# Start-up loads, the first PLE half-projection, warm-up count and the first retention slot

A Trainium2 kernel in Tile, reviewed for correctness before it was run.

## The reference

~~~python
import math
import jax, jax.numpy as jnp
from jax import lax
import numpy as np
D_MODEL = 1024
BATCH = 1
SEQ = 512
DEPTH = 2
GRID_W = 64
NA_HEADS = 8
NA_HEAD_DIM = 64
NA_WIN_ROWS = 8
NA_WIN_COLS = 16
NA_W = NA_HEADS * NA_HEAD_DIM
RET_HEADS = 4
RET_QK_DIM = 128
RET_V_DIM = 256
RET_CHUNK = 128
RET_QK_W = RET_HEADS * RET_QK_DIM
RET_V_W = RET_HEADS * RET_V_DIM
ROPE_BASE = 10000.0
IN_SIZES = (NA_W, NA_W, NA_W, RET_QK_W, RET_QK_W, RET_V_W, RET_V_W, D_MODEL, D_MODEL)
IN_SPLITS = tuple(int(s) for s in np.cumsum(IN_SIZES)[:-1])
D_IN = int(sum(IN_SIZES))
D_FF = 2816
CONV_W = 3
PLE_DIM = 256
LN_EPS = 1e-5
GN_EPS = 1e-6
DEEPNORM_ALPHA = (2.0 * DEPTH) ** 0.25
DEEPNORM_BETA = (8.0 * DEPTH) ** -0.25
kernel_name = "hybrid_na2d_retention_deepnorm_encoder"
def layer_norm(x, g, b):
    xf = x.astype(jnp.float32)
    mu = jnp.mean(xf, axis=-1, keepdims=True)
    var = jnp.mean(jnp.square(xf - mu), axis=-1, keepdims=True)
    y = (xf - mu) * lax.rsqrt(var + LN_EPS) * g.astype(jnp.float32) + b.astype(jnp.float32)
    return y.astype(x.dtype)
def rotary(x, pos):
    half = x.shape[-1] // 2
    inv = ROPE_BASE ** (-jnp.arange(half, dtype=jnp.float32) / half)
    ang = pos[:, None] * inv[None, :]
    cos, sin = jnp.cos(ang), jnp.sin(ang)
    x1, x2 = x[..., :half].astype(jnp.float32), x[..., half:].astype(jnp.float32)
    return jnp.concatenate([x1 * cos - x2 * sin, x2 * cos + x1 * sin], axis=-1).astype(x.dtype)
def neighbourhood_attention(q, k, v, rpb):
    B, T, H, dh = q.shape
    rows = T // GRID_W
    wr = min(NA_WIN_ROWS, rows)
    scale = dh ** -0.5
    q_g = q.reshape(B, rows, GRID_W, H, dh).transpose(1, 0, 3, 2, 4)
    k_g = k.reshape(B, rows, GRID_W, H, dh).transpose(0, 3, 1, 2, 4)
    v_g = v.reshape(B, rows, GRID_W, H, dh).transpose(0, 3, 1, 2, 4)
    cols = np.arange(GRID_W)
    col_start = np.clip(cols - NA_WIN_COLS // 2, 0, GRID_W - NA_WIN_COLS)
    col_idx = col_start[:, None] + np.arange(NA_WIN_COLS)[None, :]
    col_off = col_idx - cols[:, None] + (NA_WIN_COLS - 1)
    def row_step(args):
        r, q_row = args
        rs = jnp.clip(r - wr // 2, 0, rows - wr)
        k_rows = lax.dynamic_slice_in_dim(k_g, rs, wr, axis=2)
        v_rows = lax.dynamic_slice_in_dim(v_g, rs, wr, axis=2)
        k_win = jnp.take(k_rows, col_idx, axis=3)
        v_win = jnp.take(v_rows, col_idx, axis=3)
        s = jnp.einsum('bhcd,bhrckd->bhcrk', q_row, k_win).astype(jnp.float32) * scale
        row_off = rs + jnp.arange(wr) - r + (NA_WIN_ROWS - 1)
        bias = jnp.take(rpb[:, row_off], col_off, axis=2)
        s = s + bias.transpose(0, 2, 1, 3)[None].astype(jnp.float32)
        pr = jax.nn.softmax(s.reshape(B, H, GRID_W, wr * NA_WIN_COLS), axis=-1)
        pr = pr.reshape(B, H, GRID_W, wr, NA_WIN_COLS).astype(v.dtype)
        return jnp.einsum('bhcrk,bhrckd->bhcd', pr, v_win)
    out = lax.map(row_step, (jnp.arange(rows), q_g))
    return out.transpose(1, 0, 3, 2, 4).reshape(B, T, H * dh)
def retention_dir(q, k, v, gamma, include_diag):
    B, H, T, dk = q.shape
    dv = v.shape[-1]
    C = RET_CHUNK
    n = T // C
    qc = q.reshape(B, H, n, C, dk)
    kc = k.reshape(B, H, n, C, dk)
    vc = v.reshape(B, H, n, C, dv)
    log_g = jnp.log(gamma)
    i = np.arange(C)
    diff = i[:, None] - i[None, :]
    mask = (diff >= 0) if include_diag else (diff > 0)
    dpos = np.maximum(diff, 0).astype(np.float32)
    decay_in = jnp.where(mask[None], jnp.exp(log_g[:, None, None] * dpos[None]), 0.0)
    s = jnp.einsum('bhnid,bhnjd->bhnij', qc, kc) * decay_in[None, :, None]
    inner = jnp.einsum('bhnij,bhnje->bhnie', s, vc)
    zeta = jnp.exp(log_g[:, None] * (C - 1 - i).astype(np.float32))
    xi = jnp.exp(log_g[:, None] * (i + 1).astype(np.float32))
    chunk_decay = jnp.exp(log_g * C)
    kv = jnp.einsum('bhnjd,bhnje->nbhde', kc * zeta[None, :, None, :, None], vc)
    def body(S, kv_c):
        return S * chunk_decay[None, :, None, None] + kv_c, S
    S0 = jnp.zeros((B, H, dk, dv), kv.dtype)
    _, S_prev = lax.scan(body, S0, kv)
    cross = jnp.einsum('bhnid,nbhde->bhnie', qc, S_prev) * xi[None, :, None, :, None]
    return (inner + cross).reshape(B, H, T, dv)
def bidirectional_retention(q, k, v, g, decay_f, decay_b):
    B, T, H, dk = q.shape
    pos = jnp.arange(T, dtype=jnp.float32)
    qh = rotary(q.transpose(0, 2, 1, 3), pos)
    kh = rotary(k.transpose(0, 2, 1, 3), pos) * (dk ** -0.5)
    vh = v.reshape(B, T, H, RET_V_DIM).transpose(0, 2, 1, 3)
    gam_f = jax.nn.sigmoid(decay_f.astype(jnp.float32))
    gam_b = jax.nn.sigmoid(decay_b.astype(jnp.float32))
    fwd = retention_dir(qh, kh, vh, gam_f, True)
    bwd = jnp.flip(retention_dir(jnp.flip(qh, 2), jnp.flip(kh, 2), jnp.flip(vh, 2), gam_b, False), 2)
    o = (fwd + bwd).astype(jnp.float32)
    mu = jnp.mean(o, axis=-1, keepdims=True)
    var = jnp.mean(jnp.square(o - mu), axis=-1, keepdims=True)
    o = ((o - mu) * lax.rsqrt(var + GN_EPS)).astype(v.dtype)
    o = o.transpose(0, 2, 1, 3).reshape(B, T, H * RET_V_DIM)
    return jax.nn.silu(g) * o
def conv_glu_ffn(x, w_up, conv_w, conv_b, w_down):
    h = x @ w_up
    hp = jnp.pad(h, ((0, 0), (1, 1), (0, 0)))
    h = hp[:, :-2] * conv_w[0] + hp[:, 1:-1] * conv_w[1] + hp[:, 2:] * conv_w[2] + conv_b
    a, b = jnp.split(h, 2, axis=-1)
    return (jax.nn.gelu(a) * b) @ w_down
def setup_inputs(seed: int = 0) -> dict:
    key = jax.random.key(seed)
    ks = jax.random.split(key, 20)
    f32 = jnp.float32
    nrm = lambda k, shape: jax.random.normal(k, shape, f32)
    beta = DEEPNORM_BETA
    col_scale = np.ones((D_IN,), np.float32)
    col_scale[2 * NA_W:3 * NA_W] = beta
    v0 = 3 * NA_W + 2 * RET_QK_W
    col_scale[v0:v0 + RET_V_W] = beta
    gam = 1.0 - 2.0 ** (-5.0 - np.arange(RET_HEADS))
    base_logit = jnp.asarray(np.log(gam / (1.0 - gam)), f32)
    return {
        "x": nrm(ks[0], (BATCH, SEQ, D_MODEL)),
        "p": nrm(ks[1], (DEPTH, BATCH, SEQ, PLE_DIM)),
        "w_in": nrm(ks[2], (DEPTH, D_MODEL, D_IN)) * (D_MODEL ** -0.5) * jnp.asarray(col_scale),
        "na_rpb": 0.02 * nrm(ks[3], (DEPTH, NA_HEADS, 2 * NA_WIN_ROWS - 1, 2 * NA_WIN_COLS - 1)),
        "ret_decay_f": base_logit + 0.01 * nrm(ks[4], (DEPTH, RET_HEADS)),
        "ret_decay_b": base_logit + 0.01 * nrm(ks[5], (DEPTH, RET_HEADS)),
        "w_branch_a": nrm(ks[6], (DEPTH, NA_W, D_MODEL)) * (NA_W ** -0.5) * beta,
        "w_branch_b": nrm(ks[7], (DEPTH, RET_V_W, D_MODEL)) * (RET_V_W ** -0.5) * beta,
        "w_out": nrm(ks[8], (DEPTH, D_MODEL, D_MODEL)) * (D_MODEL ** -0.5) * beta,
        "ln1_g": 1.0 + 0.02 * nrm(ks[9], (DEPTH, D_MODEL)),
        "ln1_b": 0.02 * nrm(ks[10], (DEPTH, D_MODEL)),
        "w_up": nrm(ks[11], (DEPTH, D_MODEL, 2 * D_FF)) * (D_MODEL ** -0.5) * beta,
        "conv_w": nrm(ks[12], (DEPTH, CONV_W, 2 * D_FF)) * (CONV_W ** -0.5),
        "conv_b": 0.02 * nrm(ks[13], (DEPTH, 2 * D_FF)),
        "w_down": nrm(ks[14], (DEPTH, D_FF, D_MODEL)) * (D_FF ** -0.5) * beta,
        "w_ple_gate": nrm(ks[15], (DEPTH, D_MODEL, D_MODEL)) * (D_MODEL ** -0.5),
        "w_ple_proj": nrm(ks[16], (DEPTH, PLE_DIM, D_MODEL)) * (PLE_DIM ** -0.5) * beta,
        "ln2_g": 1.0 + 0.02 * nrm(ks[17], (DEPTH, D_MODEL)),
        "ln2_b": 0.02 * nrm(ks[18], (DEPTH, D_MODEL)),
    }
def reference(x, p, w_in, na_rpb, ret_decay_f, ret_decay_b, w_branch_a, w_branch_b, w_out,
              ln1_g, ln1_b, w_up, conv_w, conv_b, w_down, w_ple_gate, w_ple_proj, ln2_g, ln2_b):
    B, T, _ = x.shape
    for i in range(DEPTH):
        proj = x @ w_in[i]
        q_na, k_na, v_na, q_r, k_r, v_r, g_r, gate_a, gate_b = jnp.split(proj, IN_SPLITS, axis=-1)
        ya = neighbourhood_attention(q_na.reshape(B, T, NA_HEADS, NA_HEAD_DIM),
                                     k_na.reshape(B, T, NA_HEADS, NA_HEAD_DIM),
                                     v_na.reshape(B, T, NA_HEADS, NA_HEAD_DIM), na_rpb[i])
        yb = bidirectional_retention(q_r.reshape(B, T, RET_HEADS, RET_QK_DIM),
                                     k_r.reshape(B, T, RET_HEADS, RET_QK_DIM),
                                     v_r, g_r, ret_decay_f[i], ret_decay_b[i])
        merged = jax.nn.sigmoid(gate_a) * (ya @ w_branch_a[i]) + jax.nn.sigmoid(gate_b) * (yb @ w_branch_b[i])
        y = merged @ w_out[i]
        x = layer_norm(DEEPNORM_ALPHA * x + y, ln1_g[i], ln1_b[i])
        ffn = conv_glu_ffn(x, w_up[i], conv_w[i], conv_b[i], w_down[i])
        ple = jax.nn.sigmoid(x @ w_ple_gate[i]) * (p[i] @ w_ple_proj[i])
        x = layer_norm(DEEPNORM_ALPHA * x + ffn + ple, ln2_g[i], ln2_b[i])
    return x
_drawn_inputs = setup_inputs
def setup_inputs(seed=0):
    import zlib
    import numpy as np
    out = dict(_drawn_inputs(seed))
    spreads = {}
    factors = {'na_rpb': 54.139,
     'ret_decay_f': 22.664,
     'ret_decay_b': 22.888,
     'w_branch_a': 5.787,
     'conv_b': 8.0}
    for name, (base, spread) in spreads.items():
        noise = np.random.default_rng([zlib.crc32(name.encode()), seed]).standard_normal(out[name].shape)
        drawn = base * np.exp(spread * noise) if base else spread * noise
        out[name] = __import__('jax').numpy.asarray(drawn.astype(out[name].dtype))
    for name, factor in factors.items():
        out[name] = (out[name] * factor).astype(out[name].dtype)
    return out
~~~

## The kernel before

This version passed the check below.

Parts that the change does not touch are left out, as marked.

~~~python
import math
import numpy as np
import concourse.bass as bass
import concourse.tile as tile
from concourse import mybir
F32 = mybir.dt.float32
F32R = mybir.dt.float32r
AF = mybir.ActivationFunctionType
ALU = mybir.AluOpType
AX = mybir.AxisListType
P = 128
D = 1024
T = 512
DEPTH = 2
NCH = 148
DFF = 2816
NF = DFF // P
LN_EPS = 1e-5
GN_EPS = 1e-6
ALPHA = (2.0 * DEPTH) ** 0.25
RPB_PAD = 16
RPB_N = 8 * 15 * 31
N_UNIT = 27
N_RAW = 3
N_W = 3
N_TMP = 6
N_WARM = 9
UP0, DN0 = 82, 126
SEGS = (3, 4, 4)
LOOK = 3
HELD = {3: ("a", "c"), 4: ("c",)}
XT_HELD = (("t3",), ("t3", "t4"))
DEEP = 5
FILL = ("q1", "k1", "ga4", "nq0", "nk0", "q2", "ga5", "k2", "ga6", "nq1", "nk1", "q3", "ga7", "k3", "nq2", "nk2",
        "nq3", "nk3", "vn")
RET_AT = (1, 5, 9, 15)
NA_AT = (17, 19, 21, 23, 25, 27, 30, 32)
ORD = ('vector', 'scalar', 'tensor', 'gpsimd', 'sync')
RESIDENT = {(l, c) for l in range(DEPTH) for c in range(68, 72)}
VG0 = ("p0", "p1", "0a", "0c", "1a", "1c", "ga0", "0t1", "ga1", "0t2", "ga2", "0d", "0t3", "1t1", "0t4", "ga3", "1t2", "q0", "1d", "1t3", "k0", "1t4")
VG1 = ("0a", "0c", "1a", "1c", "ga0", "0t1", "ga1", "0t2", "ga2", "0d", "0t3", "1t1", "0t4", "ga3", "1t2", "q0", "1d", "1t3", "k0", "1t4")
VG = (VG0, VG1)
XN_AT = 6
PG = ("a", "c", "up", "t1", "up", "t2", "up", "d", "up", "t3", "up", "t4")
PG_HELD = ("t1", "t2", "t3", "t4")
PG_EARLY = "a"
PG_DEEP = 5
RES_DMA = (0, 1)
TR_AT = ("c",)
S_AT = ("up0", "t1", "t2", "up1")
A_DEEP = (4, 5, 5)
BOUND = ("p0", "t4a", "tr", "t4b", "p1")
VG_DEEP = 3
VG_EARLY = "d"
VG_HELD = (("0t1", "1t1", "0t2", "1t3", "0c", "1t2"), ("0a", "0c", "0t1", "1t1", "1t3", "1t2"))
def _ap(t, off, dims):
    return bass.AP(t.tensor, t.offset + off, [list(t.ap[0])] + [list(d) for d in dims])
class _Ordered:
    on = set()
    def __init__(self, tc, eng, name):
        self.tc, self.eng, self.name = tc, eng, name
    def __getattr__(self, op):
        f = getattr(self.eng, op)
        if self.name not in _Ordered.on:
            return f
        def g(*a, **k):
            r = f(*a, **k)
            self.tc.keep_in_program_order(r)
            return r
        return g
class _Engines:
    def __init__(self, tc):
        for n in ("vector", "scalar", "tensor", "gpsimd", "sync"):
            setattr(self, n, _Ordered(tc, getattr(tc.nc, n), n))
def _f(a):
    return a.bitcast(F32)
def trunk(tc, wpack, x_nat, x_tr, p_tr, rpb, decay, ln_par, ln_col, conv, cos_t, sin_t, dist, xi_d, zd, mask, ident_d, out):
# ... lines 78 to 80 left out
    with ExitStack() as es:
        pool = lambda name, bufs, **k: es.enter_context(tc.tile_pool(name=name, bufs=bufs, **k))
        cp = pool("const", 1)
        up = pool("unit", N_UNIT)
        xp = pool("xt", 1)
        rp = pool("raw", N_RAW)
        wp = pool("wsplit", N_W)
# ... lines 88 to 96 left out
        def unit_r(s):
            return up.tile([P, 2, 512], F32R, tag="u", name=nm(s))
        def unit_f(s, shape=(P, 1024)):
            return up.tile(list(shape), F32, tag="u", name=nm(s))
        def tmp(s, n=512):
            return tp.tile([P, n], F32, tag="t", name=nm(s))
        def bank(s):
            return pp.tile([P, 512], F32, tag="b", name=nm(s))
        def small(s, n):
            return sp.tile([P, n], F32, tag=f"s{n}", name=nm(s))
        ident = cp.tile([P, P], F32, name="ident")
        dist_sb = cp.tile([P, 384], F32, name="dist_sb")
        xi_sb = cp.tile([P, 512], F32, name="xi_sb")
        zd_sb = cp.tile([P, 4], F32, name="zd_sb")
        mask_sb = cp.tile([P, 512], F32, name="mask_sb")
        cos_sb = cp.tile([P, 512], F32, name="cos_sb")
        sin_sb = cp.tile([P, 512], F32, name="sin_sb")
        mhalf = cp.tile([P, 8], F32, name="mhalf")
        nc.gpsimd.memset(mhalf, -0.5)
        def split(hi, lo, src):
            nc.scalar.copy(hi, src)
            nc.vector.tensor_sub(lo, src, _f(hi))
        class Item:
            def __init__(self, kind, src, width, pool=None, plus=None, own=None):
# ... lines 121 to 123 left out
        def block_items(pos, held, early):
            out = []
            prev = {}
            for kind, src, plus in (("a", "a", None), ("c", "c", None), ("t1", None, "b"), ("t2", None, "d"),
                                    ("d", "d", None), ("t3", "b", "d"), ("t4", None, "c")):
                for j in range(2):
                    at = lambda q: None if q is None else pos[q, j]
                    it = Item(kind, at(src), pos["a", j][3], plus=at(plus), own=kind in ("a", "t3"), pool=held.get(kind))
                    if kind in ("a", "t1", "t2", "t4"):
                        if j in prev:
# ... lines 134 to 139 left out
        def down_items(l, s):
            cb, n = DN0 + 2 * sum(SEGS[:s]), SEGS[s]
            pos = {}
            if n == 4:
                for i, q in enumerate("acbd"):
                    for j in range(2):
                        pos[q, j] = (l, cb + 2 * i + j, 0, 1024)
            else:
                for i, q in enumerate("acbd"):
                    pos[q, 0] = (l, cb + i, 0, 1024)
                    pos[q, 1] = (l, cb + 4 + i // 2, 512 * (i % 2), 512)
            held = {k: up for k in HELD[n]}
            if s == len(SEGS) - 1:
# ... lines 153 to 188 left out
        class Stream:
# ... lines 190 to 220 left out
            def fetch(self, it, part=None):
                l, c, o, w = it.src
                if it.raw is None:
                    if it.own:
                        it.raw = up.tile([P, 1024], F32, tag="u", name=nm("raw" + it.kind))
                    else:
                        it.raw = rp.tile([P, 1024], F32, tag="raw", name=nm("raw"))
                cs = slice(0, w) if part is None else slice(part * 512, (part + 1) * 512)
                nc.sync.dma_start(it.raw[:, cs], wpack[l, c][:, o + cs.start:o + cs.stop])
                if it.plus is not None:
                    self.add(it)
            def load(self, n, part=None):
                while self.nload < min(n, len(self.seq)):
                    it = self.seq[self.nload]
# ... lines 235 to 241 left out
            def prep(self, n, part=None):
                while self.nprep < min(n, len(self.seq)):
# ... lines 244 to 246 left out
                    if it.hl is None:
                        if it.pool is xp:
                            if self.xw is None:
                                self.xw = [xp.tile([P, 8, 2, 512], F32R, tag="xt", name=nm("xw")), 0]
                            it.hl = tuple(self.xw[0][:, self.xw[1] + i].rearrange("p a b -> p (a b)") for i in range(2))
                            self.xw[1] += 2
                        else:
                            pl, th, tl = (up, "u", "u") if it.pool is not None else (wp, "hi", "lo")
                            it.hl = (pl.tile([P, 1024], F32R, tag=th, name=nm("hi")), pl.tile([P, 1024], F32R, tag=tl, name=nm("lo")))
                    hi, lo = it.hl
                    cs = slice(0, it.width) if part is None else slice(part * 512, (part + 1) * 512)
                    split(hi[:, cs], lo[:, cs], it.raw[:, cs])
                    if part == 0:
                        return
                    if it.nxt is not None:
                        it.nxt.raw = it.raw
                        if it.nxt.kind == "t1" and it.nxt.block in self.late:
# ... lines 264 to 267 left out
                    self.nprep += 1
            def get(self, ahead=None):
                if ahead is None:
                    n, room = self.nget + 1, N_W - (self.seq[self.nget].pool is None)
                    while n < min(len(self.seq), self.nget + 1 + self.deep):
                        it = self.seq[n]
                        if it.pool is None:
# ... lines 275 to 281 left out
                else:
                    self.prep(self.nget + 1 + ahead)
                self.load(self.nprep + LOOK)
                it = self.seq[self.nget]
                w, it.hl = it.hl, None
                self.nget += 1
                return w
        ws = Stream()
        def mm3(ps, lh, ll, rh, rl, start, stop, more=False):
            nc.tensor.matmul(ps, lh, rh, start=start, stop=False, skip_group_check=more)
            nc.tensor.matmul(ps, lh, rl, start=False, stop=False, skip_group_check=more)
            nc.tensor.matmul(ps, ll, rh, start=False, stop=stop, skip_group_check=more)
        def gemm_t(xs, nk=8, wt=None, off=0):
            hi, lo = ws.get() if wt is None else wt
            ps = bank("gt")
            for k in range(nk):
                c = slice(off + k * P, off + (k + 1) * P)
                xh, xl = xs(k)
                mm3(ps, hi[:, c], lo[:, c], xh, xl, k == 0, k == nk - 1)
            return ps
        def gn_part(ps, lh, w, c, t, nchunk):
            hi, lo = w
            for kk in range(2):
                k = 2 * c + kk
                r = slice(kk * 512, (kk + 1) * 512)
                mm3(ps, lh(k, 0, t), lh(k, 1, t), hi[:, r], lo[:, r], k == 0, k == 2 * nchunk - 1)
        def gemm_n(lh, nchunk, pss, upto=None, post=None, ahead=lambda c: None):
            pss += [bank("gn") for _ in range(4)]
            for c in range(nchunk if upto is None else upto):
                w = ws.get(ahead(c))
                for t in range(4):
                    gn_part(pss[t], lh, w, c, t, nchunk)
                    if post is not None and c == nchunk - 1:
                        post(t, pss[t])
                yield
        def gemm_n_tok(lh, nchunk, pss, first):
            w = [ws.get(ahead=nchunk - 1 - c) for c in range(first, nchunk)]
            for t in range(4):
                if t >= len(pss):
                    pss.append(bank("gn"))
                for c in range(first, nchunk):
                    gn_part(pss[t], lh, w[c - first], c, t, nchunk)
                yield t
        def drain(g):
            for _ in g:
                pass
        def rstd_of(var, eps, n):
# ... lines 329 to 332 left out
            return r
        def to_xt(xt, z, t):
            for h in range(2):
                ps = bank("tr")
                for k in range(4):
                    nc.tensor.transpose(ps[:, k * P:(k + 1) * P], z[:, (4 * h + k) * P:(4 * h + k + 1) * P], ident)
                s3 = ps.rearrange("p (k c) -> p k c", c=P)
                split(xt[:, 4 * h:4 * h + 4, 0, t * P:(t + 1) * P], xt[:, 4 * h:4 * h + 4, 1, t * P:(t + 1) * P], s3)
        def ln_consts(l, which):
            g = unit_f("lng")
            b = unit_f("lnb")
            nc.sync.dma_start(g, ln_par[l, 2 * which:2 * which + 1, :].to_broadcast([P, D]))
            nc.sync.dma_start(b, ln_par[l, 2 * which + 1:2 * which + 2, :].to_broadcast([P, D]))
            return g, b
        def ln_tile(z, st, g, b, parts):
            mv = small("mv", 2)
            nc.vector.bn_aggr(mv, st)
            r = rstd_of(mv[:, 1:2], LN_EPS, 1)
            nc.vector.scalar_tensor_tensor(z, z, mv[:, 0:1], g, op0=ALU.subtract, op1=ALU.mult)
            for i in range(parts):
                c = slice(i * D // parts, (i + 1) * D // parts)
                nc.vector.scalar_tensor_tensor(z[:, c], z[:, c], r, b[:, c], op0=ALU.mult, op1=ALU.add)
        def proj_ln(lh, nchunk, z, add, g, b, done, follow):
            st = [sp.tile([P, 2, 6], F32, tag="bn", name=nm("bn")) for _ in range(4)]
            def half(t, cb, ps):
                zz = z[t][:, cb * 512:(cb + 1) * 512]
                add(zz, ps)
                nc.vector.bn_stats(st[t][:, cb, :], zz)
            n1 = nchunk - 4
            deep = 4 + follow
            drain(gemm_n(lh, nchunk, [], post=lambda t, ps: half(t, 0, ps), ahead=lambda c: max(2, deep - 2 * (nchunk + n1 - 1 - c))))
            pss = []
            drain(gemm_n(lh, nchunk, pss, upto=n1, ahead=lambda c: max(2, deep - 2 * (n1 - 1 - c))))
            for t in gemm_n_tok(lh, nchunk, pss, nchunk - 4):
                half(t, 1, pss[t])
                ln_tile(z[t], st[t], g, b, 2 if t == 3 else 1)
                if t:
                    done(t - 1)
        warm = tp.tile([P, 512], mybir.dt.bfloat16, tag="t", name="warm")
        nc.vector.memset(warm, 0.0)
        wps = bank("warm")
        for _ in range(N_WARM):
            nc.tensor.matmul(wps, warm[:, :P], warm, start=True, stop=True)
        xt = xp.tile([P, 8, 2, 512], F32R, tag="xt", name="xt_0")
        xf = {}
        def x_load(h, q, kp, part=slice(0, 2)):
            if (h, kp) not in xf:
                xf[h, kp] = unit_f("xf", (P, 2, 2, 256))
            nc.sync.dma_start(xf[h, kp][:, part, q, :], x_tr[h, q, kp][:, part, :])
        def x_split(h, q, kp, part=slice(0, 2)):
            ts, k0 = slice(h * 256, (h + 1) * 256), 4 * q + 2 * kp
            r = slice(k0 + part.start, k0 + part.stop)
            split(xt[:, r, 0, ts], xt[:, r, 1, ts], xf[h, kp][:, part, q, :])
        _Ordered.on = set(ORD)
        ws.late = {0: [], 1: []}
        pst = unit_f("pst")
        for i in range(2):
            nc.sync.dma_start(pst[:, i * 512:(i + 1) * 512], p_tr[0][:, i * 512:(i + 1) * 512])
            ws.load(1, part=i)
        ws.load(2)
        ptr = {0: [unit_r("ptr") for _ in range(2)]}
        for q in range(2):
            for kp in range(2):
                x_load(0, q, kp)
                ws.load(min(5, 3 + 2 * q + kp))
        for q in range(2):
            for kp in range(2):
                x_load(1, q, kp)
        for i in range(2):
            split(ptr[0][i][:, 0, :], ptr[0][i][:, 1, :], pst[:, i * 512:(i + 1) * 512])
            ws.prep(1, part=i)
        def first_half():
            for q in range(2):
                for kp in range(2):
                    x_split(0, q, kp)
                yield
        def second_half():
            ws.load(10)
            ws.load(11)
            nc.sync.dma_start(mask_sb, mask)
            nc.sync.dma_start(dl, decay.to_broadcast([P, NDL]))
            nc.sync.dma_start(zd_sb, zd)
            nc.sync.dma_start(cos_sb, cos_t)
            nc.sync.dma_start(sin_sb, sin_t)
            nc.sync.dma_start(xi_sb, xi_d.to_broadcast([P, 512]))
            nc.sync.dma_start(dist_sb, dist)
            nc.sync.dma_start(ident, ident_d)
            yield
            for q in range(2):
                for kp in range(2):
                    x_split(1, q, kp)
            yield
            yield from decay_logs()
            yield
        NDL = DEPTH * 8
        lgs = cp.tile([P, NDL], F32, name="lgs")
        dl = cp.tile([P, NDL], F32, name="dl_0")
        nlg = cp.tile([P, NDL], F32, name="nlg")
        zeta = cp.tile([P, DEPTH * 4, 4], F32, name="zeta")
        def decay_logs():
            e, den, s2, acc = (cp.tile([P, NDL], F32, name=f"dl_{i}") for i in range(1, 5))
            nc.vector.tensor_scalar_mul(e, dl, -1.0)
            nc.vector.tensor_tensor(e, e, dl, ALU.min)
            nc.scalar.activation(e, e, AF.Exp)
            yield
            nc.vector.tensor_scalar_add(den, e, 2.0)
            nc.vector.reciprocal(den, den)
            nc.vector.tensor_mul(e, e, den)
            nc.vector.tensor_mul(s2, e, e)
            nc.vector.memset(acc, 1.0 / 21.0)
            for d in range(19, 0, -2):
                nc.vector.tensor_mul(acc, acc, s2)
                nc.vector.tensor_scalar_add(acc, acc, 1.0 / d)
            nc.vector.scalar_tensor_tensor(acc, e, 2.0, acc, op0=ALU.mult, op1=ALU.mult)
            nc.vector.tensor_scalar_min(dl, dl, 0.0)
            nc.vector.tensor_sub(lgs, dl, acc)
            nc.vector.tensor_scalar_mul(nlg, lgs, -1.0)
            for l in range(DEPTH):
                for h in range(4):
                    for d in range(2):
                        i = 8 * l + 4 * d + h
                        nc.vector.tensor_scalar_mul(zeta[:, 4 * l + h, 2 * d:2 * d + 2], zd_sb[:, 2 * d:2 * d + 2], lgs[:, i:i + 1])
            yield
            nc.scalar.activation(zeta, zeta, AF.Exp)
        scr = dp.tile([T, D], F32, name="x_scr")
        rscr = dp.tile([DEPTH, T, D], F32, name="r_scr")
        def ple_in(l):
            pst = unit_f("pst")
            nc.sync.dma_start(pst, p_tr[l])
            ptr[l] = [unit_r("ptr") for _ in range(2)]
            for k in range(2):
                split(ptr[l][k][:, 0, :], ptr[l][k][:, 1, :], pst[:, k * 512:(k + 1) * 512])
        def ple_half(l, cb):
            if cb == 0:
                pk[:] = [unit_f("pp") for _ in range(4)]
            def keep(t, ps):
                nc.scalar.copy(pk[t][:, cb * 512:(cb + 1) * 512], ps)
            drain(gemm_n(lambda k, s, t: ptr[l][k][:, s, t * P:(t + 1) * P], 1, [], post=keep))
        pk = []
        def ple_keep(l):
            for t in range(4):
                nc.sync.dma_start(rscr[l][t * P:(t + 1) * P, :], pk[t])
            yield
        gscr = dp.tile([8, P, 512], F32, name="g_scr")
        pending = None
        for l in range(DEPTH):
            xs = lambda k: (xt[:, k, 0, :], xt[:, k, 1, :])
            lhx = lambda k, s, t: xt[:, k, s, t * P:(t + 1) * P]
            Vh, Vl, G, qr, kr, qx, kf, wx = ({} for _ in range(8))
            ybt = {}
            def v_tile(hp, t, src):
                if (hp, t // 2) not in Vh:
                    Vh[hp, t // 2] = unit_r("vh")
                    Vl[hp, t // 2] = unit_r("vl")
                split(Vh[hp, t // 2][:, t % 2, :], Vl[hp, t // 2][:, t % 2, :], src)
            def g_tile(hp, t, ng):
                if (hp, t // 2) not in G:
                    G[hp, t // 2] = unit_f("g", (P, 2, 512))
                nc.scalar.activation(G[hp, t // 2][:, t % 2, :], ng, AF.Silu, scale=-1.0)
            def vg_sums(xf):
                S = {k: (up.tile([P, 4, 256], F32R, tag="u", name=nm("sh")), up.tile([P, 4, 256], F32R, tag="u", name=nm("sl")))
                     for k in ("t1", "t2", "t3", "d")}
                op = dict(op0=ALU.mult, op1=ALU.subtract)
                v = lambda t: t.rearrange("p (k c) -> p k c", k=2)
                f = {}
                def parts(kind):
                    for kp in range(2):
                        r = slice(2 * kp, 2 * kp + 2)
                        nc.scalar.copy(S[kind][0][:, r, :], v(f[kind, kp]))
                    for kp in range(2):
                        r = slice(2 * kp, 2 * kp + 2)
                        nc.vector.tensor_sub(S[kind][1][:, r, :], v(f[kind, kp]), _f(S[kind][0][:, r, :]))
                for kp in range(2):
                    f["t1", kp] = tmp("s1")
                    nc.vector.tensor_sub(v(f["t1", kp]), xf[1, kp][:, :, 1, :], xf[1, kp][:, :, 0, :])
                parts("t1")
                yield S
                for kp in range(2):
                    f["t2", kp] = tmp("s2")
                    nc.vector.scalar_tensor_tensor(v(f["t2", kp]), v(f["t1", kp]), -1.0, xf[0, kp][:, :, 0, :], **op)
                parts("t2")
                yield
                for kp in range(2):
                    f["d", kp] = tmp("s4")
                    nc.vector.scalar_tensor_tensor(v(f["d", kp]), v(f["t2", kp]), -1.0, xf[0, kp][:, :, 1, :], **op)
                parts("d")
                yield
                for kp in range(2):
                    f["t3", kp] = tmp("s3")
                    nc.vector.tensor_sub(v(f["t3", kp]), xf[0, kp][:, :, 0, :], xf[1, kp][:, :, 0, :])
                parts("t3")
                yield
            def vg(steps):
                u, v, keep = {}, {}, {}
                two = lambda name: [bank(name) for _ in range(2)]
                S = None
                def product(kind, ps, first):
                    lh = {"a": lambda k, s, i: xt[:, k, s, i * P:(i + 1) * P],
                          "c": lambda k, s, i: xt[:, 4 + k, s, i * P:(i + 1) * P],
                          "t4": lambda k, s, i: xt[:, 4 + k, s, 256 + i * P:256 + (i + 1) * P]}.get(kind)
                    if lh is None:
                        lh = lambda k, s, i: S[kind][s][:, k, i * P:(i + 1) * P]
                    for j in range(2):
                        hi, lo = ws.get()
                        for i in range(2):
                            for kk in range(2):
                                k, r = 2 * j + kk, slice(kk * 512, (kk + 1) * 512)
                                mm3(ps[i], lh(k, 0, i), lh(k, 1, i), hi[:, r], lo[:, r], first and k == 0, k == 3, not first)
                def copies(ps, name):
                    out = [tmp(name) for _ in range(2)]
                    for i in range(2):
                        nc.scalar.copy(out[i], ps[i])
                    return out
                ws.deep = VG_DEEP
                for key in VG[l]:
                    for g in steps.get(key, ()):
                        r = next(g, None)
                        S = r if isinstance(r, dict) else S
                    if key[0] not in "01":
                        fill[key[:-1]](int(key[-1]))
                        continue
                    hp, kind = int(key[0]), key[1:]
                    if kind == "a":
                        u[hp] = two("u")
                        product(kind, u[hp], True)
                        p1 = keep[hp, "p1"] = copies(u[hp], "p1")
                        if 0 in ws.late:
                            behind = small("behind", 1)
                            nc.gpsimd.tensor_tensor(behind, p1[0][:, :1], p1[0][:, :1], ALU.subtract)
                            ws.flush(0)
                    elif kind == "c":
                        w = two("w")
                        product(kind, w, True)
                        p1 = keep.pop((hp, "p1"))
                        for i, t in enumerate(p1):
                            nc.vector.tensor_add(t, t, w[i])
                        for i, t in enumerate(p1):
                            v_tile(hp, i, t)
                    elif kind == "t1":
                        v[hp] = two("v")
                        product(kind, v[hp], True)
                        if hp == 0:
                            ws.flush(1)
                        p5 = unit_f("p5", (P, 2, 512))
                        keep[hp, "p5"] = [p5[:, i] for i in range(2)]
                        for i in range(2):
                            nc.scalar.copy(p5[:, i], v[hp][i])
                    elif kind == "t2":
                        product(kind, u[hp], False)
                        keep[hp, "u2"] = copies(u[hp], "u2")
                    elif kind == "d":
                        product(kind, v[hp], False)
                        for i, t in enumerate(keep.pop((hp, "u2"))):
                            nc.vector.tensor_add(t, t, v[hp][i])
                            g_tile(hp, i, t)
                    elif kind == "t3":
                        product(kind, u[hp], False)
                        for i, t in enumerate(keep.pop((hp, "p5"))):
                            nc.vector.tensor_add(t, t, u[hp][i])
                            g_tile(hp, 2 + i, t)
                    else:
                        product(kind, u[hp], False)
                        for i in range(2):
                            v_tile(hp, 2 + i, u[hp][i])
# ... lines 597 to 611 left out
            def decays(h):
                w = unit_f("wx", (P, 2, 512))
                lf, lb = 8 * l + h, 8 * l + 4 + h
                W = w[:, 0, :384]
# ... lines 616 to 638 left out
            def ret_head(h):
                q, k, k1, W = qr.pop(h), kr.pop(h), kf.pop(h), wx.pop(h)[:, 0, :]
                A = []
# ... lines 642 to 676 left out
                for tq in range(2):
# ... lines 678 to 688 left out
                    st = sp.tile([P, 2, 6], F32, tag="bn", name=nm("gn"))
                    mv = sp.tile([P, 2, 2], F32, tag="gmv", name=nm("gmv"))
# ... lines 691 to 709 left out
            HALVES = ((slice(0, 64), slice(64, 128)), (slice(64, 128), slice(0, 64)))
# ... lines 711 to 737 left out
            def na_v():
# ... lines 739 to 742 left out
                def vn_tile(t, ps):
                    u = vn[t] = up.tile([P, 8, 2, 64], F32R, tag="u", name=nm("vn"))
# ... lines 745 to 747 left out
            def na_head(h):
                m, rr = h // 2, (h % 2) * 64
                tb = bp.tile([P, 249], F32, tag="tb", name=nm("tb"))
                nc.sync.dma_start(tb, rpb[l, h])
                B = bp.tile([P, 512], F32, tag="B", name=nm("B"))
# ... lines 753 to 755 left out
                S = unit_f("S")
# ... lines 757 to 892 left out
            xt = xp.tile([P, 8, 2, 512], F32R, tag="xt", name=nm("x1t"))
# ... lines 894 to 913 left out
            cw = bp.tile([P, 2 * NF, 4], F32, tag="cw", name=nm("cw"))
# ... lines 915 to 917 left out
            R = [unit_f("R") for _ in range(4)]
# ... lines 919 to 947 left out
            def up_step(j, last_pair):
# ... lines 949 to 951 left out
                if j % 2 == 0:
                    if p % 2 == 0:
                        a11p[0] = up.tile([P, 2, 2, 256], F32R, tag="u", name=nm("a11"))
# ... lines 955 to 980 left out
            def pg():
# ... lines 982 to 987 left out
                for key in PG:
# ... lines 989 to 992 left out
                    for k in S_AT:
                        if k == name:
                            r = next(sg)
                            S = r if isinstance(r, dict) else S
# ... lines 997 to 1055 left out
            st = [sp.tile([P, 2, 6], F32, tag="bn", name=nm("bn")) for _ in range(4)]
            for s, n in enumerate(SEGS):
# ... lines 1058 to 1092 left out
                def into(t, c, ps, op=ALU.add):
                    nc.vector.tensor_tensor(R[t][:, c], R[t][:, c], ps, op)
                def stats(t, cb):
                    if fin:
                        nc.vector.bn_stats(st[t][:, cb, :], R[t][:, (N1, N2)[cb]])
                if fin and last:
                    g2c, b2c = ln_consts(l, 1)
                if fin and not last:
                    gb = cp.tile([P, 2, 8], F32, name="gb")
# ... lines 1102 to 1122 left out
                def norm_b(t, R=R):
                    for c in (N1, N2):
                        nc.vector.scalar_tensor_tensor(R[t][:, c], R[t][:, c], rs[t], b2c[:, c], op0=ALU.mult, op1=ALU.add)
                        nc.sync.dma_start(out[t * P:(t + 1) * P, c], R[t][:, c])
                def out_pair(t, xt, xf, R=R):
                    h = t // 2
                    for k in range(4):
# ... lines 1130 to 1168 left out
                for i in range(2):
                    into(i, N2, v[i], ALU.subtract)
                    stats(i, 1)
                    if fin:
                        moments(i)
                product("t3", u, False)
                if fin:
                    for i in range(2):
                        if last:
                            norm_gb(i)
                        else:
                            norm(i)
                            nc.sync.dma_start(scr[i * P:(i + 1) * P, :], R[i])
                for i in range(2):
                    into(2 + i, N2, u[i], ALU.subtract)
                    into(2 + i, N1, u[i])
                    stats(2 + i, 1)
                if not fin:
                    product("t4", x4, s == 0)
                    continue
                t4 = products("t4", x4, s == 0)
                for k in BOUND if not last else ("t4a", "t4b"):
                    if k[0] == "p":
                        ple_half(l + 1, int(k[1]))
                    elif k == "tr":
                        ws.xw = None
                        xt = xp.tile([P, 8, 2, 512], F32R, tag="xt", name=nm("xt"))
                        xf = {}
                        drain(out_pair(0, xt, xf))
                    else:
                        i = "ab".index(k[2]) + 2
# ... lines 1200 to 1202 left out
                        moments(i)
                        if not last:
                            norm(i)
                            nc.sync.dma_start(scr[i * P:(i + 1) * P, :], R[i])
                if last:
                    norm_gb_end(1)
# ... lines 1209 to 1212 left out
def _stat(w):
    K, N = w.shape
    return w.reshape(K // P, P, N // P, P).transpose(2, 1, 0, 3).reshape(N // P, P, K)
def _mov(w):
    K, N = w.shape
    return w.reshape(K // 256, 2, P, N // 512, 512).transpose(3, 0, 2, 1, 4).reshape(N // 512, K // 256, P, 1024)
def _blocks(w):
    q = w.reshape(NF // 2, 2, P, 2, 512)
    piece = lambda k, p0, p1: q[p0:p1, "ab".find(k) < 0 and 1 or 0, :, int(k in "bd")].transpose(1, 0, 2).reshape(P, -1)
    ch, p0 = [], 0
    for n in SEGS:
# ... lines 1224 to 1230 left out
def _pack(w_in, w_ba, w_bb, w_out, w_up, w_down, w_pg, w_pp):
    ch = []
    q_na, k_na, v_na, q_r, k_r, v_r, g_r, ga, gb = np.split(w_in, np.cumsum([512, 512, 512, 512, 512, 1024, 1024, 1024])[:], axis=1)
    vr, gr, qr, kr = _mov(v_r), _mov(g_r), _stat(q_r), _stat(k_r)
    for hp in range(2):
# ... lines 1236 to 1246 left out
    for m in range(0, 8, 2):
        ch.append(np.concatenate([sba[m], sba[m + 1]], axis=1))
    ch += list(_mov(w_out).reshape(-1, P, 1024))
    ch += list(_mov(w_pp).reshape(-1, P, 1024))
    ch += list(_mov(w_pg).reshape(-1, P, 1024))
    su = _stat(w_up)
    for i in range(NF):
# ... lines 1254 to 1257 left out
def _rpb_windows(rpb):
    flat = np.pad(rpb.reshape(DEPTH, RPB_N), ((0, 0), (RPB_PAD, RPB_PAD)))
    h = np.arange(8)[:, None, None, None] * 465
    rq = np.arange(8)[None, :, None, None]
    u = np.arange(16)[None, None, :, None]
    idx = RPB_PAD + h + (7 - rq) * 31 + 7 - u + np.arange(249)
    return flat[:, idx.reshape(8, P, 249)]
def _consts():
    half = 64
    f = np.float32
    inv = (f(10000.0) ** (-np.arange(half, dtype=f) / f(half))).astype(f)
    ang = np.arange(T, dtype=f)[None, :] * inv[:, None]
    cos, sin = np.cos(ang).astype(f), np.sin(ang).astype(f)
    cos_t = np.concatenate([cos, cos], 0)
    sin_t = np.concatenate([sin, -sin], 0)
    dist = (np.arange(384)[None, :] - np.arange(P)[:, None] - 128).astype(f)
    n = np.arange(T)
    xi = np.where(n < 256, 256 - n, n - 255).astype(f)[None, :]
    zd = np.where(n < 256, 255 - n, n - 256).astype(f).reshape(4, P).T
    u = np.arange(P) % 16
    j = np.arange(32)
    vi = (j[None, :] - u[:, None] >= 0) & (j[None, :] - u[:, None] < 16)
    ve = (j[None, :] // 16) == (u[:, None] // 8)
    mk = lambda v: np.tile(np.where(v, 0.0, -1e30).astype(f).reshape(P, 2, 1, 16), (1, 1, 8, 1)).reshape(P, 256)
    mask = np.concatenate([mk(vi), mk(ve)], 1)
    return cos_t, sin_t, dist, xi, zd, mask, np.eye(P, dtype=f)
def kernel(x, p, w_in, na_rpb, ret_decay_f, ret_decay_b, w_branch_a, w_branch_b, w_out,
           ln1_g, ln1_b, w_up, conv_w, conv_b, w_down, w_ple_gate, w_ple_proj, ln2_g, ln2_b):
    import concourse.bacc as bacc
    from concourse.bass_utils import run_bass_kernel_spmd
    A = lambda v: np.asarray(v)
    (x, p, w_in, na_rpb, ret_decay_f, ret_decay_b, w_branch_a, w_branch_b, w_out, ln1_g, ln1_b, w_up, conv_w, conv_b,
     w_down, w_ple_gate, w_ple_proj, ln2_g, ln2_b) = map(A, (
        x, p, w_in, na_rpb, ret_decay_f, ret_decay_b, w_branch_a, w_branch_b, w_out, ln1_g, ln1_b, w_up, conv_w, conv_b,
        w_down, w_ple_gate, w_ple_proj, ln2_g, ln2_b))
    cos_t, sin_t, dist, xi, zd, mask, ident = _consts()
    xx = x.reshape(T, D)
    arr = {
        "wpack": np.stack([_pack(w_in[i], w_branch_a[i], w_branch_b[i], w_out[i], w_up[i], w_down[i], w_ple_gate[i],
                                 w_ple_proj[i]) for i in range(DEPTH)]),
        "x_nat": xx,
        "x_tr": xx.T.reshape(2, 2, 2, P, 2, 256).transpose(4, 0, 1, 3, 2, 5),
        "p_tr": p.reshape(DEPTH, T, 2, P).transpose(0, 3, 2, 1).reshape(DEPTH, P, 2 * T),
        "rpb": _rpb_windows(na_rpb),
        "decay": np.concatenate([ret_decay_f, ret_decay_b], 1).reshape(1, DEPTH * 8),
        "ln_par": np.stack([ln1_g, ln1_b, ln2_g, ln2_b], 1),
        "ln_col": np.stack([ln2_g, ln2_b], 1).reshape(DEPTH, 2, 8, P).transpose(0, 3, 1, 2),
        "conv": np.concatenate([conv_w, conv_b[:, None]], 1).reshape(DEPTH, 4, 2 * NF, P).transpose(0, 3, 2, 1),
        "cos_t": cos_t, "sin_t": sin_t, "dist": dist, "xi": xi, "zd": zd, "mask": mask, "ident": ident,
    }
    arr = {k: np.ascontiguousarray(v) for k, v in arr.items()}
    nc = bacc.Bacc("TRN2", target_bir_lowering=False, num_devices=1)
    args = [nc.dram_tensor(f"in_{k}", v.shape, F32, kind="ExternalInput").ap() for k, v in arr.items()]
    o = nc.dram_tensor("out_0", (T, D), F32, kind="ExternalOutput").ap()
    with tile.TileContext(nc) as tc:
        trunk(tc, *args, o)
    r = run_bass_kernel_spmd(nc, [{f"in_{k}": v for k, v in arr.items()}], core_ids=[0])
    return r.results[0]["out_0"].reshape(1, T, D)
~~~

## The change

The change shortens the start of the kernel. The transposed input arrives in four large contiguous DMAs instead of eight smaller ones, and the PLE input and first weight chunk are loaded whole. The first PLE half-product is issued by K-half across four PSUM banks, with the products that need only `hi` ahead of those that need `lo`, so the tensor engine can start before every split has finished. The warm-up burst grows to cover the wait for data, and the first retention head starts one filler step earlier.

~~~diff
--- before.py
+++ after.py
@@ -23,18 +23,17 @@
 N_UNIT = 27
 N_RAW = 3
 N_W = 3
 N_TMP = 6
-N_WARM = 9
+N_WARM = 14
 UP0, DN0 = 82, 126
 SEGS = (3, 4, 4)
 LOOK = 3
 HELD = {3: ("a", "c"), 4: ("c",)}
 XT_HELD = (("t3",), ("t3", "t4"))
 DEEP = 5
-FILL = ("q1", "k1", "ga4", "nq0", "nk0", "q2", "ga5", "k2", "ga6", "nq1", "nk1", "q3", "ga7", "k3", "nq2", "nk2",
-        "nq3", "nk3", "vn")
-RET_AT = (1, 5, 9, 15)
+FILL = ("q1", "k1", "ga4", "nq0", "nk0", "q2", "ga5", "k2", "ga6", "nq1", "nk1", "q3", "ga7", "k3", "nq2", "nk2", "nq3", "nk3", "vn")
+RET_AT = (0, 5, 9, 15)
 NA_AT = (17, 19, 21, 23, 25, 27, 30, 32)
 ORD = ('vector', 'scalar', 'tensor', 'gpsimd', 'sync')
 RESIDENT = {(l, c) for l in range(DEPTH) for c in range(68, 72)}
 VG0 = ("p0", "p1", "0a", "0c", "1a", "1c", "ga0", "0t1", "ga1", "0t2", "ga2", "0d", "0t3", "1t1", "0t4", "ga3", "1t2", "q0", "1d", "1t3", "k0", "1t4")
@@ -374,31 +373,26 @@
         for _ in range(N_WARM):
             nc.tensor.matmul(wps, warm[:, :P], warm, start=True, stop=True)
         xt = xp.tile([P, 8, 2, 512], F32R, tag="xt", name="xt_0")
         xf = {}
-        def x_load(h, q, kp, part=slice(0, 2)):
-            if (h, kp) not in xf:
-                xf[h, kp] = unit_f("xf", (P, 2, 2, 256))
-            nc.sync.dma_start(xf[h, kp][:, part, q, :], x_tr[h, q, kp][:, part, :])
-        def x_split(h, q, kp, part=slice(0, 2)):
+        def x_load(h, kp):
+            xf[h, kp] = unit_f("xf", (P, 2, 2, 256))
+            nc.sync.dma_start(xf[h, kp], x_tr[h, kp])
+        def x_split(h, q, kp):
             ts, k0 = slice(h * 256, (h + 1) * 256), 4 * q + 2 * kp
-            r = slice(k0 + part.start, k0 + part.stop)
-            split(xt[:, r, 0, ts], xt[:, r, 1, ts], xf[h, kp][:, part, q, :])
+            split(xt[:, k0:k0 + 2, 0, ts], xt[:, k0:k0 + 2, 1, ts], xf[h, kp][:, :, q, :])
         _Ordered.on = set(ORD)
         ws.late = {0: [], 1: []}
         pst = unit_f("pst")
-        for i in range(2):
-            nc.sync.dma_start(pst[:, i * 512:(i + 1) * 512], p_tr[0][:, i * 512:(i + 1) * 512])
-            ws.load(1, part=i)
+        nc.sync.dma_start(pst, p_tr[0])
         ws.load(2)
         ptr = {0: [unit_r("ptr") for _ in range(2)]}
-        for q in range(2):
-            for kp in range(2):
-                x_load(0, q, kp)
-                ws.load(min(5, 3 + 2 * q + kp))
-        for q in range(2):
-            for kp in range(2):
-                x_load(1, q, kp)
+        for kp in range(2):
+            x_load(0, kp)
+            ws.load(3 + kp)
+        ws.load(5)
+        for kp in range(2):
+            x_load(1, kp)
         for i in range(2):
             split(ptr[0][i][:, 0, :], ptr[0][i][:, 1, :], pst[:, i * 512:(i + 1) * 512])
             ws.prep(1, part=i)
         def first_half():
@@ -466,9 +460,23 @@
             if cb == 0:
                 pk[:] = [unit_f("pp") for _ in range(4)]
             def keep(t, ps):
                 nc.scalar.copy(pk[t][:, cb * 512:(cb + 1) * 512], ps)
-            drain(gemm_n(lambda k, s, t: ptr[l][k][:, s, t * P:(t + 1) * P], 1, [], post=keep))
+            lh = lambda k, s, t: ptr[l][k][:, s, t * P:(t + 1) * P]
+            if l or cb:
+                drain(gemm_n(lh, 1, [], post=keep))
+                return
+            hi, lo = ws.get()
+            pss = [bank("gn") for _ in range(4)]
+            for k in range(2):
+                r = slice(k * 512, (k + 1) * 512)
+                for t in range(4):
+                    for s in range(2):
+                        nc.tensor.matmul(pss[t], lh(k, s, t), hi[:, r], start=k == s == 0, stop=False)
+                for t in range(4):
+                    nc.tensor.matmul(pss[t], lh(k, 0, t), lo[:, r], start=False, stop=k == 1)
+                    if k:
+                        keep(t, pss[t])
         pk = []
         def ple_keep(l):
             for t in range(4):
                 nc.sync.dma_start(rscr[l][t * P:(t + 1) * P, :], pk[t])
@@ -1295,9 +1303,9 @@
     arr = {
         "wpack": np.stack([_pack(w_in[i], w_branch_a[i], w_branch_b[i], w_out[i], w_up[i], w_down[i], w_ple_gate[i],
                                  w_ple_proj[i]) for i in range(DEPTH)]),
         "x_nat": xx,
-        "x_tr": xx.T.reshape(2, 2, 2, P, 2, 256).transpose(4, 0, 1, 3, 2, 5),
+        "x_tr": xx.T.reshape(2, 2, 2, P, 2, 256).transpose(4, 1, 3, 2, 0, 5),
         "p_tr": p.reshape(DEPTH, T, 2, P).transpose(0, 3, 2, 1).reshape(DEPTH, P, 2 * T),
         "rpb": _rpb_windows(na_rpb),
         "decay": np.concatenate([ret_decay_f, ret_decay_b], 1).reshape(1, DEPTH * 8),
         "ln_par": np.stack([ln1_g, ln1_b, ln2_g, ln2_b], 1),
~~~

## The check

The check is the build for the chip, then a run in the instruction-level simulator with its race detector on. The run must end, and the outputs must be finite and agree with the reference within bounds. The ways it can end:

A. it passes
B. a data race: two accesses to the same memory (SBUF, PSUM or DRAM) that nothing orders, a PSUM bank conflict among them
C. a semaphore race: a wait that different increments can meet, or an increment or clear that is not ordered with a wait and can change what the wait sees
D. deadlock or hang: instructions wait on each other for ever, whether the build finds the cycle, the simulator stops, or the run times out
E. NaN or inf turns up in an output or on the way
F. wrong values: finite, but they differ from the reference by more than the check allows
G. a read of memory that was never written or still holds another tile's data, or an access out of bounds
H. the build refuses the kernel: no space, an operand or instruction that the hardware rules do not allow, or a check of the builder such as low-precision accumulation
I. the chip stops the program with an error

## The review, before the run

**Input layout.** `xx.T.reshape(2, 2, 2, P, 2, 256)` has axes (q, kp, part, p, h, t).
- The new `transpose(4, 1, 3, 2, 0, 5)` gives (h, kp, p, part, q, t), so `x_tr[h, kp]` is [128, 2, 2, 256] in the order part, q, t.
- The tile is `unit_f("xf", (P, 2, 2, 256))`, and the old code also filled it as `[:, part, q, :]`.
- `x_split` reads `xf[h, kp][:, :, q, :]` into chunks `k0:k0 + 2` with k0 = 4q + 2kp, which is source row 512q + 256kp + 128part + p. This is correct.
- `vg_sums` reads `xf[1, kp][:, :, 1, :]` and keeps the same meaning.
- Both visible `x_split` callers pass only (h, q, kp), so dropping `part` is safe.

**Load order and slots.** Raw loads advance 2, 3, 4, 5 as before.
- The first five items are p0, p1, two own `0a` chunks in the unit pool, and the first `0c`. That uses three `raw` slots against `N_RAW = 3`.
- Unit tiles still start with `pst`, two `ptr`, then the `xf` tiles and the own raw tiles. No tile is added.
- `ws.load(2)` fetches item 0 whole. The later `ws.prep(1, part=i)` still splits it by halves, and each half was written by that DMA. No unwritten bytes are read.

**PLE half-product.** The branch runs only for l = 0, cb = 0. `ple_half(l + 1, ...)` and cb = 1 keep `gemm_n`.
- Per token tile the products are xh·wh, xl·wh and xh·wl for k = 0 and 1, the same six as two `mm3` calls.
- `start=k == s == 0` is true only when both are zero. `stop=k == 1` falls on the last product of each tile.
- Each `pss[t]` is a [128, 512] fp32 tile, one whole bank. The four open groups therefore cannot clear each other's written bits, since the Trainium skill's PSUM page gives the zero region as one bank by the written quadrants. `gemm_n` with several chunks already keeps four groups open this way.
- `keep` comes after the stopping matmul of the same bank, and `pk` is allocated just before. Tile orders the copy after the write.
- `ws.get()` takes the same default path as `ws.get(ahead(c))` with None, so the preparation of later weights is emitted at the same point.
- Allocating banks after `get` is harmless, because slots are given at first write.
- `hi[:, r]` with r = 512k matches the `_mov` chunk layout of two 512-wide K rows.
- Only fp32 summation order changes, which is rounding level.

**Order and deadlock at start.** All five engines keep program order. The matmuls wait only on splits issued earlier, and the `keep` copies wait only on matmuls issued before them. No backward edge appears. The warm bank has no reader and is freed after the fourteenth matmul, each of which opens and closes its own group.

**`RET_AT` 1 to 0.** This place deserves the least trust, because the loop that consumes it is not shown.
- Head 0 pops `qr`, `kr`, `kf` and `wx`. `q0` and `k0` are in both `VG0` and `VG1`, and the V and G tiles for hp = 0 are finished by `0t4` and `0t3`. Its projection data is ready before filler 0.
- The other starts are unchanged: head 1 at 5 follows q1 and k1 (0, 1), head 2 at 9 follows q2 and k2 (5, 7), head 3 at 15 follows q3 and k3 (11, 13).
- Live unit tiles at the start of head 0 should fall, since q1's output need not exist yet. V takes 8 and G takes 4, and the xt sums were last read by earlier matmuls. Pressure on 27 units should not grow.
- Weight order should follow the filler sequence, which is unchanged; the code that builds the stream is not shown.
- The remaining risk is a hidden rule such as preparing `decays(0)` at index minus one, or testing the index after incrementing. That would break the build with a missing key or change a slot cycle. No visible line indicates either.

Chances: A 0.82, B 0.01, C 0.01, D 0.06, E 0.01, F 0.03, G 0.02, H 0.04, I 0.00.

Forecast: A

## The result

The version passed the check. It also gave the right result on a Trainium2 chip.

## Which parts matter

Each of these was run through the same check:

- the change without its part at lines 470 to 470 (from `drain(gemm_n(lambda k, s, t: ptr[l][k][:, s, t * P:(t + 1) * P], 1, []`) of the kernel before: passed the check

## Why

**Input layout.** The axes of `xx.T.reshape(2, 2, 2, P, 2, 256)` are q, kp, part, p, h, t. `transpose(4, 1, 3, 2, 0, 5)` gives h, kp, p, part, q, t, so `x_tr[h, kp]` is [128, 2, 2, 256]. That is the shape and order of `unit_f("xf", (P, 2, 2, 256))`.

The reader `xf[h, kp][:, :, q, :]` then lands in chunks starting at `4 * q + 2 * kp`, which is row 512q + 256kp of the transposed input. `vg_sums` indexes the same tile in the same order. Swapping the two size-2 axes, as in `transpose(4, 1, 3, 0, 2, 5)`, would keep every shape legal. It would exchange part and q and give finite, wrong values (not run).

**Loads and slots.** The four `xf` tiles are still first written in the same places relative to the raw weight tiles. The visible targets of `ws.load` still climb 2, 3, 4, 5. No unit or raw tile is added.

Item 0 is now fetched whole, while `ws.prep(1, part=i)` still splits it by halves. The halves lie inside what the one DMA wrote. Had only one half of item 0 been fetched, the split of the other half would have read unwritten bytes (not run).

**First PLE half-product.** Each of the four token tiles gets xh·wh, xl·wh and xh·wl for both values of k, the six products that two `mm3` calls issue.
- `start=k == s == 0` is a chained comparison, true only on the first product of each bank. `start=s == 0` would restart the bank at k = 1 and lose the k = 0 sum. `start=k == 0` would start twice, and the second start would drop xh·wh (neither run).
- The four groups are open together, but each `bank("gn")` is a [128, 512] fp32 tile and fills a whole bank. The Trainium skill's PSUM page puts the reach of a starting matmul at one bank by the quadrants written, so no group clears another. Two tiles packed into one bank would have broken this (not run).
- `keep(t, pss[t])` stands directly after the matmul with `stop=k == 1` on that bank, so the copy is traced after its producers and Tile orders it behind them.
- The order of the terms within each sum changes. Only rounding can differ.

The one part run shows that the change without this rewrite also passes. The remaining edits therefore do not need it to pass the check.

**Engine order.** `_Ordered.on = set(ORD)`, set after the warm-up matmuls, keeps each engine in program order from there on, as far as the shown lines tell. The splits of `ptr[0]` and of item 0 are issued before `ple_half(0, 0)`, so its matmuls wait only on earlier work. A split traced after the matmuls that read its output would not have been a producer they wait for; they would have read a tile not yet written (not run).

**Retention slot.** `RET_AT` now begins with 0. `q0` and `k0` are in both `VG0` and `VG1`. V for the first pair is complete at `0t4`, and G at `0t3`, so these inputs of head 0 precede the first filler; the call that fills `wx` for head 0 is not shown. The other heads keep their slots. A start of `ret_head(0)` ahead of `k0` would presumably have found no key at `kr.pop(h)` (not run).

**Warm-up.** Fourteen matmuls instead of nine write a bank that no shown line reads, from a `warm` tile filled by `memset`.

**Not settled.** The loop that uses `RET_AT` is left out above, so for index 0 the pass itself is the evidence. The layout, load, warm-up and retention edits were not run apart from one another. No timing is shown, so whether any part helps speed stays open.

## On a chip

The result says that this version also gave the right result on a Trainium2 chip, so its values are not left to the simulator alone. PSUM status bits left by an earlier kernel, which the Trainium skill's PSUM page says persist between executes, cannot enter the new product, because by the code each of its banks opens with a starting matmul. Nothing shown gives the time on the chip.

## The review in hindsight

The forecast was right. Two steps decided it. One was tracing the axes of `x_tr` through the DMA into `xf` and on to `x_split`. The other was listing start, stop and the six products per bank in the new `ple_half`, with the finding that each `pss[t]` is "one whole bank".

The review gave least trust to `RET_AT`, and closed what could be closed by comparing each slot with the position of its `q` and `k` fillers. It said plainly that the consuming loop was not shown, and kept 0.06 for a deadlock and 0.04 for the build. Its statement that pressure on the 27 unit slots "should not grow" is an estimate and not a full count of live tiles; the pass agrees with it but does not prove it.

## What to carry to other kernels

When several DMAs are merged by permuting a host array, follow every axis by name to the last reader, because axes of equal size can be swapped without any shape error. When products of several accumulation groups are interleaved, list per bank which matmul starts, which one stops, and whether each product appears once; groups that are open together must not each start in the same bank and quadrant, so check that they have separate banks or quadrants, or use an idiom that the Trainium skill's PSUM page gives for a shared one, such as one shared start on the first matmul issued there with disjoint columns. When a work item moves earlier in a schedule, compare its new slot with the position of each of its producers.
